# A change to a kernel

A Trainium2 kernel in raw Bass. Each change is traced through the code before it is run; then its result is given, and at the end why.

## The inputs

From the reference program:

~~~python
D_MODEL = 1024
BATCH = 1
SEQ = 2048
DEPTH = 1
EXPAND = 2
D_MIX = EXPAND * D_MODEL
D_CONV = D_MIX // 2
D_GMLP = D_MIX - D_CONV
CONV_GROUPS = 8
CONV_GROUP_DIM = D_CONV // CONV_GROUPS
GMLP_HEADS = 8
GMLP_HEAD_DIM = D_GMLP // GMLP_HEADS
CONV_WIDTH = 31
CONV_HALF = CONV_WIDTH // 2
CHUNK = 128
EPS = 1e-6
D_IN = 3 * D_CONV + 3 * D_GMLP
SPLITS = (D_CONV, 2 * D_CONV, 3 * D_CONV, 3 * D_CONV + D_GMLP, 3 * D_CONV + 2 * D_GMLP)
_first_inputs = first_inputs
_narrow_inputs = first_inputs
D_MIX_2 = D_MODEL
HYENA_WIDTH = D_MIX_2 // 2
POOL_WIDTH = D_MIX_2 - HYENA_WIDTH
HYENA_ORDER = 2
N_DIRECTIONS = 2
SHORT_CONV = 3
FILTER_EMB = 33
FILTER_BANDS = (FILTER_EMB - 1) // 2
FILTER_HIDDEN = 64
FAST_DECAY_PCT = 0.3
SLOW_DECAY_PCT = 1.5
DECAY_TARGET = 1e-2
POOL_WINDOWS = (2, 4, 8, 16)
POOL_GROUP = POOL_WIDTH // len(POOL_WINDOWS)
HYENA_IN = (HYENA_ORDER + 1) * HYENA_WIDTH
PROJ_WIDTH = HYENA_IN + HYENA_WIDTH + 2 * POOL_WIDTH
GRID_W = 64
ATT_HEADS = 8
def setup_inputs(seed=0):
    out = dict(first_inputs(seed))
    for name, value in second_inputs(seed + 1).items():
        if name != "x":
            out[name + "_2"] = value
    for name, value in third_inputs(seed + 2).items():
        if name != "x":
            out[name + "_3"] = value
    return out
def setup_inputs(seed=0):
    import zlib
    import numpy as np
    out = dict(_drawn_inputs(seed))
    spreads = {}
    factors = {'b_out_3': 8.0}
    for name, (base, spread) in spreads.items():
        noise = np.random.default_rng([zlib.crc32(name.encode()), seed]).standard_normal(out[name].shape)
        drawn = base * np.exp(spread * noise) if base else spread * noise
        out[name] = __import__('jax').numpy.asarray(drawn.astype(out[name].dtype))
    for name, factor in factors.items():
        out[name] = (out[name] * factor).astype(out[name].dtype)
    return out
~~~

## The kernel

This version passes the check below. Parts that the changes do not touch are left out, as marked.

~~~python
import math
from contextlib import ExitStack
import numpy as np
import concourse.bass as bass
from concourse import mybir
F32 = mybir.dt.float32
F32R = mybir.dt.float32r
ACT = mybir.ActivationFunctionType
ALU = mybir.AluOpType
AXX = mybir.AxisListType.X
S_LEN = 2048
D = 1024
EPS = 1e-6
TWO_PI = 2 * math.pi
# ... lines 15 to 17 left out
class Sig:
    def __init__(self, c, sem, step, n):
        self.c, self.sem, self.step, self.n, self.at = c, sem, step, n, {}
    def up(self, ev):
        self.n[0] += self.step
        if self.c.counting:
            assert ev not in self.at, ev
            self.at[ev] = self.n[0]
        assert self.at[ev] == self.n[0], ev
        return self.sem, self.step
# ... lines 28 to 31 left out
    def end(self):
        return self.sem, max(self.at.values(), default=0)
class Count:
    def wait_ge(self, sem, value):
        return self
    def then_inc(self, sem, value):
        return self
# ... lines 39 to 47 left out
        self.bank, self.before = {}, {}
# ... lines 49 to 53 left out
        self.before[key] = self.held.get(b)
# ... lines 55 to 59 left out
def make_context(nc, ctx, A):
# ... lines 61 to 70 left out
    def dsig(name, on=None):
        return sig(name, on, 16)
    c.sig, c.dsig = sig, dsig
    c.NF = 52688
    c.pair = ctx.enter_context(nc.sbuf_tensor("pair", [128, 2, 128], mybir.dt.int32))
# ... lines 76 to 85 left out
    def view(name, off, *dims, r=False):
        n = 1
        for d in dims:
            n *= d
        assert off + n <= c.NF, (name, off, dims)
        v = nc.alloc_sbuf_tensor_at(name, [128, n], F32R if r else F32, offset=base + 4 * off, align_bytes=4)[:, :]
        if len(dims) == 2:
            return v.rearrange("p (a b) -> p a b", b=dims[1])
        if len(dims) == 3:
            return v.rearrange("p (a b c) -> p a b c", b=dims[1], c=dims[2])
        return v
    c.view = view
# ... lines 98 to 103 left out
    c.R0 = 1330
# ... lines 105 to 110 left out
    c.Y = nc.dram_tensor("y_tiles", (16, 128, S_LEN), F32, kind="Internal").ap()
    c.GD = nc.dram_tensor("g_tiles", (24, 128, S_LEN), F32, kind="Internal").ap()
    c.const_ld, c.const_ms = dsig("const_ld"), sig("const_ms")
    c.by_act, c.by_dve = sig("bank_read_by_act"), sig("bank_read_by_dve")
# ... lines 115 to 120 left out
    c.row_ld = [dsig(f"row_ld{i}") for i in range(8)]
# ... lines 122 to 124 left out
def take_bank(e, c, key, banks=None):
    banks = banks or c.banks
    p = banks.take(key)
    before = banks.before[key]
    if before is not None:
        e.wait_ge(*emptied(c, before))
    return p
# ... lines 132 to 137 left out
        self.raw = c.view(f"wraw_{blk}", off, 2, 1024)
# ... lines 139 to 150 left out
        dram, col = self.tiles[n]
# ... lines 152 to 175 left out
        tb, j = i // 4, (i % 4) * 128
# ... lines 177 to 184 left out
def out_half(e, c, p, KT, yh, yl, WO, h, before=None):
    for k in range(KT):
        if before is not None:
            before(k)
        wh, wl = WO[:, k, h * 512:(h + 1) * 512], WO[:, k, 1024 + h * 512:1024 + (h + 1) * 512]
        e.matmul(p[:, :], yh(k), wh, start=k == 0, stop=False)
        e.matmul(p[:, :], yh(k), wl, start=False, stop=False)
        t = e.matmul(p[:, :], yl(k), wh, start=False, stop=k == KT - 1)
    return t
# ... lines 194 to 260 left out
    L = S_LEN
# ... lines 262 to 268 left out
    tb = np.stack([2048 - n - 32 * i for n in range(32)])
# ... lines 270 to 286 left out
def window_constants():
# ... lines 288 to 297 left out
    pair = np.stack([same & (s <= t), same & (s >= t)]).astype(np.int32)
# ... lines 299 to 317 left out
    def col(name):
        t, a, n = cols[name]
        return c.pcol[:, t, a:a + n]
# ... lines 321 to 323 left out
    c.cols, c.col, c.convw = cols, col, convw
def b1_layout(c):
    L = c.b1 = K()
    R0, R2, view, take = c.R0, c.R2, c.view, c.take
    param_cols(c)
    L.ss, L.rstd = view("b1_ss", take(16), 16), view("b1_rstd", take(16), 16)
    L.ms, L.cs = view("b1_ms", take(16), 16), view("b1_cs", take(8), 8)
    L.rows = [view(f"b1_x{i}", R0 + 3 * 8192 + i * 1024, 1024) for i in range(8)] + \
             [view(f"b1_x{8 + i}", R2 + 10240 + i * 1024, 1024) for i in range(8)]
    L.wa = view("w_ada", R0, 6, 8, 512)
# ... lines 334 to 336 left out
    L.W = Stream(c, 1, R2, 4, tiles, lambda n: 2 if n > 40 and n % 2 else 1)
    L.srow = view("ada_row", R2 + 2048, 2048)
    L.grow, L.brow = view("gate_row_sb", R2 + 4096, 1024), view("gate_bias", R2 + 5120, 1024)
    L.tmp = view("ht_tmp", R2 + 6144, 4, 512)
    L.junk = view("b1_junk", R2 + 6144, 1024)
    L.praw = view("par_raw", R2 + 8192, 4, 128)
    o = R2 + 10240
    L.AP = [view("conv_in0", o, 2080), view("conv_in1", o + 2080, 2080)]
    L.CV = view("conv_acc", o + 4160, 2048)
    L.sgt = view("b1_sig", o + 6208, 2, 512)
    L.ost = view("b1_ost", o + 7232, 2, 512)
    L.bst = view("v_stats", take(384), 16, 24)
    L.mv, L.rs = view("v_mv", take(32), 16, 2), view("v_rs", take(16), 16)
    L.s2 = view("x1_ss", take(32), 2, 16)
    L.WO = view("wo1", R0, 16, 2048, r=True)
    L.woraw = view("wo1_raw", R2 + 12288, 4, 1024)
    L.LD = view("o1_ld", R2, 4, 1024)
    L.fg, L.gate = view("final_g", R2 + 4096, 1024), view("gate_b", R2 + 5120, 1024)
    L.BT, L.wsT = view("sg_bias", R2 + 6144, 8, 128), view("w_s_t", R2 + 7168, 8, 128)
    p = [R2 + 8192, R2 + 12288]
    L.yh = [view(f"o1_yh{q}", p[q], 2, 1024, r=True) for q in range(2)]
    L.yl = [view(f"o1_yl{q}", p[q] + 2048, 2, 1024, r=True) for q in range(2)]
    L.sq = [view(f"o1_sq{q}", p[q] + 1024, 1024) for q in range(2)]
    L.red = [view(f"o1_red{q}", p[q] + 3072, 256) for q in range(2)]
    L.mu = [view(f"o1_mu{q}", p[q] + 3328, 128) for q in range(2)]
    L.rsd = [view(f"o1_rsd{q}", p[q] + 3456, 128) for q in range(2)]
    L.X, L.T = view("o1_x", R2 + 16384, 1024), view("o1_t", R2 + 17408, 1024)
    L.GR = c.nc.dram_tensor("gate_row", (1024,), F32, kind="Internal").ap()
    L.VR = c.nc.dram_tensor("v_rows", (S_LEN, D), F32, kind="Internal").ap()
    L.slots, n = [], 0
    for ch in range(8):
        L.slots += [("w", n), ("w", n + 1)]
        for tb in range(4):
# ... lines 370 to 374 left out
        for tb in range(4):
# ... lines 376 to 381 left out
    L.conv, jobs = {}, []
    for at, s in enumerate(L.slots):
        many = {"glu": 4, "a": 4, "gate": 4, "bg": 2, "u": 2, "v": 6, "conv": 62}.get(s[0], 0)
        L.conv[at], jobs = jobs[:many], jobs[many:]
        if s[0] == "conv":
            jobs = [(s[1], h, j) for h in range(2) for j in range(31)]
    L.conv_rest = jobs
    L.ostr, L.sgr, L.sg_user = {}, {}, {}
# ... lines 390 to 397 left out
    L.ost_at = {n: s for s, n in L.ostr.items()}
    sig, dsig = c.sig, c.dsig
    L.par_zero, L.par_ld, L.par_tr = sig("par_zero"), dsig("par_ld"), sig("par_turned")
    L.x_ld = [dsig(f"x_ld{q}") for q in range(4)]
    L.ost_out = [dsig(f"b1_out{q}", L.x_ld[q]) for q in range(2)]
    L.wa_ld = [dsig(f"w_ada_ld{q}") for q in range(2)]
    L.brow_ld = dsig("gate_bias_ld")
    L.stat, L.scaled = sig("b1_row_stats"), sig("b1_rows_scaled")
    L.ada, L.ms_done = sig("ada_done"), sig("ada_shift_scale")
    L.gate_st = dsig("gate_row_st")
    L.pads = sig("conv_pads")
    L.conv_step = sig("conv_step")
    L.cv_out = [dsig(f"conv_out{h}") for h in range(2)]
    L.bn = sig("v_stats_done")
    L.wo_ld = [dsig(f"wo_ld{r}") for r in range(4)]
    L.wo_hi, L.wo_lo_dve, L.wo_lo_pool = sig("wo_hi"), sig("wo_lo_dve"), sig("wo_lo_pool")
    c.wo_ld, c.wo_hi, c.wo_lo_dve, c.wo_lo_pool = L.wo_ld, L.wo_hi, L.wo_lo_dve, L.wo_lo_pool
    L.mv_done, L.o_ld, L.c_ld = sig("v_mean_var"), [dsig(f"o1_ld{q}") for q in range(4)], dsig("o1_const_ld")
    L.o_act, L.o_dve, L.o_pool, L.o_pe = sig("o1_act"), sig("o1_dve"), sig("o1_pool"), sig("o1_pe")
    L.xin, L.x1_st = dsig("o1_x_ld"), dsig("x1_st")
def b1_sp(e, c):
    L, A = c.b1, c.A
# ... lines 420 to 453 left out
    L = c.b1
# ... lines 455 to 458 left out
    L = c.b1
# ... lines 460 to 481 left out
    L = c.b1
# ... lines 483 to 485 left out
    L, A, col = c.b1, c.A, c.col
# ... lines 487 to 504 left out
        e.activation(L.junk, L.rows[i], ACT.Square, accum_out=L.ss[:, i:i + 1]).then_inc(*L.stat.up(("sq", i)))
# ... lines 506 to 510 left out
    for tb in range(4):
# ... lines 512 to 532 left out
        elif s[0] in ("glu", "bg"):
# ... lines 534 to 541 left out
        elif s[0] in ("gate", "v"):
# ... lines 543 to 568 left out
def b1_ost_free(e, c, r):
    L = c.b1
    if r >= 2:
        e.wait_ge(*L.ost_out[r % 2][1, r - 2])
        before = L.ost_at[r - 2]
# ... lines 574 to 576 left out
    L = c.b1
# ... lines 578 to 580 left out
    L, A = c.b1, c.A
# ... lines 582 to 629 left out
        e.activation(L.T, L.X, ACT.Square, accum_out=s).then_inc(*L.o_act.up(("xsq", i)))
# ... lines 631 to 634 left out
        e.activation(L.T, L.X, ACT.Square, accum_out=L.s2[:, 1, i:i + 1]).then_inc(*L.o_act.up(("x1sq", i)))
# ... lines 636 to 638 left out
    L, col = c.b1, c.col
# ... lines 640 to 655 left out
    for tb in range(4):
# ... lines 657 to 718 left out
    L = c.b1
# ... lines 720 to 722 left out
    L = c.b1
# ... lines 724 to 760 left out
        e.scalar_tensor_tensor(rsd, p[:, 128:256], 1.0 / D, rsd, ALU.mult, ALU.subtract).then_inc(*c.by_dve.up(("st", i)))
# ... lines 762 to 799 left out
    L = c.b1
    for tb in range(4):
# ... lines 802 to 835 left out
def b1_pe(e, c):
    L = c.b1
# ... lines 838 to 856 left out
    for tb in range(4):
# ... lines 858 to 910 left out
    for i in range(16):
        q = i % 2
        def before(k):
            if k == 0:
                e.wait_ge(*L.o_dve["l0", i])
            if k == 8:
                e.wait_ge(*L.o_pool["l1", i])
            if i == 0:
                e.wait_ge(*(L.wo_lo_pool if k % 2 else L.wo_lo_dve)[1, k])
# ... lines 920 to 933 left out
    for tb in range(4):
# ... lines 935 to 941 left out
def b2_layout(c):
    L = c.b2 = K()
    R0, R2, view, sig, dsig = c.R0, c.R2, c.view, c.sig, c.dsig
# ... lines 945 to 947 left out
    L.W = Stream(c, 2, R2, 3, [(w_in, q * 128) for q in cols], lambda n: 1)
    o = R2 + 8192
    L.rows = view("b2_rows", o, 8, 1024)
    L.B = [view(f"b2_b{i}", o + 2064 * i, 2064) for i in range(4)]
    L.ost = view("b2_ost", o + 8256, 4, 512)
    L.ec = view("edge_counts", o + 10304, 4, 16)
    L.pw = view("pool_w", c.take(512), 4, 128)
    L.slots = []
# ... lines 956 to 977 left out
    L.ostr = {}
# ... lines 979 to 981 left out
    B = c.b1
# ... lines 983 to 1093 left out
def b2_dve(e, c):
# ... lines 1095 to 1109 left out
    for s in L.slots:
        if s[0] == "pool":
# ... lines 1112 to 1122 left out
            cur, nxt, lo, hi, d = L.B[2], L.B[3], 1, 2063, 1
            for m in range(g):
# ... lines 1125 to 1127 left out
                cur, nxt, lo, hi, d = nxt, cur, lo + d, hi - d, 2 * d
# ... lines 1129 to 1210 left out
def hy_layout(c):
# ... lines 1212 to 1233 left out
    B = c.b1
# ... lines 1235 to 1416 left out
def hy_dve(e, c):
# ... lines 1418 to 1422 left out
    hi = float(np.float32(6.28125))
    mid = float(np.float32(TWO_PI - 6.28125))
    lo = float(np.float32(TWO_PI - 6.28125 - float(np.float32(TWO_PI - 6.28125))))
# ... lines 1426 to 1696 left out
def o2_pool(e, c):
# ... lines 1698 to 1720 left out
    for i in range(16):
# ... lines 1722 to 1725 left out
        X = L.X[:, i % 2, :]
# ... lines 1727 to 1729 left out
def o2_pe(e, c):
# ... lines 1731 to 1747 left out
    for i in range(16):
        q = i % 2
        def before(k):
            if k == 0:
                e.wait_ge(*L.yl_done[i])
            if i == 0:
                e.wait_ge(*(c.wo_lo_pool if k % 2 else c.wo_lo_dve)[2, k])
        for h in range(2):
            p = take_bank(e, c, ("out", 2, i, h))
            out_half(e, c, p, 8, lambda k: L.yh[q][:, k * 128:(k + 1) * 128], lambda k: L.yl[q][:, k * 128:(k + 1) * 128],
                     L.WO, h, before if h == 0 else None).then_inc(*L.o_pe.up((i, h)))
# ... lines 1759 to 1765 left out
def b3_layout(c):
    L = c.b3 = K()
    view, sig, dsig, R0 = c.view, c.sig, c.dsig, c.R0
# ... lines 1769 to 1776 left out
    L.WO, L.WOraw = view("wo3", R0, 8, 2048, r=True), view("wo3_raw", R0, 8, 2048)
    o = al(2048)
    L.rows, L.QC, L.KC = view("x2_rows_sb", o, 2, 1024), view("chain_q", o, 2, 512), view("chain_kv", o + 1024, 2, 512)
    o = at[0]
    L.OST, L.RQ = view("b3_ost", al(1536), 3, 512), view("rec_q", al(512), 512)
# ... lines 1782 to 1788 stand in the diff
    L.QD, L.KD, L.KE, L.QE = (view(f"rec_{n}", al(m * 256), m, 256) for n, m in (("qd", 2), ("kd", 2), ("ke", 2), ("qe", 4)))
    L.K32 = [view(f"rec_k32_{d}", al(512), 2, 256) for d in range(2)]
# ... lines 1791 to 1793 left out
    L.lb, L.SB = view("o3_shift", o + 1024, 1024), view("chain_s", o + 2048, 8, 128)
# ... lines 1795 to 1808 left out
    def dram(name, *shape):
        return c.nc.dram_tensor(name, shape, F32, kind="Internal").ap()
# ... lines 1811 to 1818 left out
    H, B1, B2 = c.hy, c.b1, c.b2
# ... lines 1820 to 1824 left out
    L.pool0 = sig("b3_zeros", B1.pads)
# ... lines 1826 to 1829 left out
    L.qe_st, L.kv_st, L.o_st = [dsig(f"chain_q_st{i}") for i in range(4)], [dsig(f"chain_kv_st{i}") for i in range(2)], [dsig(f"rec_o_st{i}") for i in range(2)]
    L.vis_ld, L.v_ld = [dsig(f"att_ld{i}", H.b_ld[i]) for i in range(2)], [dsig(f"att_v_ld{i}", H.k_ld[i]) for i in range(2)]
    L.sg_ld, L.y_st = [dsig(f"att_gate_ld{i}", H.b_ld[2 + i]) for i in range(2)], [dsig(f"att_y_st{i}", H.dec_ld[i]) for i in range(2)]
    L.a_pe, L.a_act, L.a_dve, L.b_pe, L.b_dve = sig("att_pe"), sig("att_act"), sig("att_dve"), sig("bias_flipped"), sig("bias_masked")
    L.ch_ld, L.fo_ld = [dsig(f"chain_ld{i}", H.a_ld[i]) for i in range(2)], [dsig(f"fin_ld{i}", s) for i, s in enumerate(H.a_ld[2:4] + H.u_ld[0:2])]
# ... lines 1835 to 1841 stand in the diff
    L.tiles, slots, pre, post = [], [], {}, {}
    def before(s, *step):
        pre.setdefault(s, []).append(step)
    def after(s, *step):
        post.setdefault(s, []).append(step)
    def col(kind, i, column):
        L.tiles.append((kind, i, column))
        slots.append([("col", len(L.tiles) - 1, tb, kind, i)])
    def pair(kind, q, column):
        n = len(L.tiles)
        assert n % 2 == 0
# ... lines 1853 to 1886 stand in the diff
        n = units[0][1]
        last[n] = s
# ... lines 1889 to 1891 left out
    for n in range(144):
        u = slots[last[n]][0]
        L.last_unit[n] = u
        if n >= 4:
            after(last[n - 4], "ld", n)
            before(last[n - 4] + 2, "split", n)
    L.begin = [36 * tb for tb in range(4)]
# ... lines 1899 to 1908 stand in the diff
        if d:
            after(e + 2, "qst", n)
            after(e + 4, "kvst", n)
# ... lines 1912 to 1921 stand in the diff
        L.first_step.setdefault(v, m)
        L.last_step[v] = m
    L.avs = [(v, a) for v, (pr, groups, g0, g1) in enumerate(L.visits) for a in groups]
    def att_at(m, s):
        v, a, j = L.steps[m]
        after(s, "qk", m)
        before(s + 1, "div", m)
        after(s + 1, "turn", m)
        after(s + 2, "val", m)
        if j == 0:
            before(s, "sg", L.avs.index((v, a)))
        if j == 3:
            if where.get(m + 1) == s:
                after(s + 2, "att_o", L.avs.index((v, a)))
            else:
                before(s + 3, "att_o", L.avs.index((v, a)))
    for pr in range(4):
        after(5 + 6 * pr, "bias_ld", pr)
# ... lines 1940 to 1989 stand in the diff
            L.order += [("turn_x", 4 * (s // 36) + j) for j in range(4)]
        if s < 144:
            L.order += slots[s]
            if s + 6 in L.begin:
                L.order += [("row_ld", 4 * ((s + 6) // 36) + j) for j in range(2)]
# ... lines 1995 to 2001 stand in the diff
            L.ostr[u] = len(L.ostr)
    L.put_of = {}
# ... lines 2004 to 2007 left out
def levels(L, n):
    tb, hd, d, h_ = L.units[n]
    s, out = n % 2, []
    for B, X in ((128, L.X[0]), (64, L.X[1]), (32, L.X[2])):
# ... lines 2012 to 2030 left out
def b3_sp(e, c):
# ... lines 2032 to 2035 left out
    def ld(n):
# ... lines 2037 to 2041 left out
    def row_ld(i):
# ... lines 2043 to 2060 left out
    def visit(v):
        pr, groups, g0, g1 = L.visits[v]
# ... lines 2063 to 2122 left out
    for s in L.order:
# ... lines 2124 to 2161 left out
        elif k == "ost":
# ... lines 2163 to 2165 left out
            e.dma_start(L.OD[hd][:, 512 * tb:512 * tb + 512], L.O[:, b % 2, :]).then_inc(*L.o_st[b % 2].up(b))
        elif k == "wo":
            if s[1] == 0:
                e.wait_ge(*L.done[L.last_unit[143]])
            if s[1] >= 4:
                e.wait_ge(*L.wo_hi[s[1] - 4])
            e.dma_start(L.WOraw[:, s[1], 1024:2048], A["w_out_3"][0][s[1] * 128:(s[1] + 1) * 128, :]).then_inc(*L.wo_ld[s[1] % 4].up(("wo", s[1])))
        elif k == "ch_ld":
# ... lines 2174 to 2176 left out
            if n < 2:
                for q in range(4):
                    e.wait_ge(*L.qe_st[q].end())
                for q in range(2):
                    e.wait_ge(*L.kv_st[q].end())
                    e.wait_ge(*L.o_st[q].end())
            else:
                e.wait_ge(*L.ch_pe[n - 2])
                e.wait_ge(*L.ch_dve[n - 2, 0])
            e.dma_start(L.QC[:, n % 2, :], L.QED[hd][:, sl]).then_inc(*L.ch_ld[n % 2].up((n, "q")))
            e.dma_start(L.KC[:, n % 2, :], L.KVD[hd][:, sl]).then_inc(*L.ch_ld[n % 2].up((n, "kv")))
        elif k == "fin_ld":
            n = s[1]
            tb, hd = chain_unit(n)
            sl = slice(512 * tb, 512 * tb + 512)
            if n >= 4:
# ... lines 2193 to 2198 stand in the diff
        elif k == "fin2":
            for n in (s[1] - 1, s[1]):
                tb, hd = chain_unit(n)
                e.wait_ge(*L.fin_d[n, 1])
                e.dma_start(c.Y[4 + hd][:, 512 * tb:512 * tb + 512], L.FO[n % 4]).then_inc(*L.ry_st[n % 4].up(n))
        elif k == "o_const":
            e.wait_ge(*L.r_pe[63, "out", 1])
            for q in range(3):
                e.wait_ge(*L.ost_st[q].end())
# ... lines 2208 to 2234 stand in the diff
    L, b_in = c.b3, c.col("b_in_3")
    for s in b2_done(c):
        e.wait_ge(*s)
    def split(n):
        e.wait_ge(*L.w_ld[n % 4][n])
        e.activation(L.W[:, n % 4, 0:1024], L.Wraw[:, n % 4, 1024:2048], ACT.Copy).then_inc(*L.hi.up(n))
# ... lines 2241 to 2247 left out
    def unit(u):
        n, tb, kind, i = u[1:5]
        if kind == "f":
# ... lines 2251 to 2254 left out
            e.activation(L.FG[:, d, :], L.pb[u][:, :], ACT.Sigmoid, bias=b_in[:, 20 + 4 * d + hd:21 + 4 * d + hd]).then_inc(*c.by_act.up(u))
        elif kind in ("rg", "ag"):
# ... lines 2257 to 2260 left out
            e.activation(L.OST[:, r % 3, :], L.pb[u][:, :], ACT.Silu, bias=b_in[:, b:b + 1]).then_inc(*c.by_act.up(u))
# ... lines 2262 to 2285 left out
    for s in L.order:
# ... lines 2287 to 2305 left out
        elif k == "prod":
# ... lines 2307 to 2310 left out
            e.activation(L.AT[:, n % 2, :], L.ra["prod", n][:, 0:256], ACT.Copy).then_inc(*L.r_act.up((n, "at")))
        elif k == "state":
            n = s[1]
            if L.units[n][2]:
# ... lines 2315 to 2317 left out
                e.activation(L.KVS[:, n % 2, :], L.rb["kv", n][:, 256:512], ACT.Copy).then_inc(*c.by_act.up(("kv", n)))
        elif k == "out":
            n = s[1]
            tb, hd, d, h = L.units[n]
            if d and h:
                b = 4 * tb + hd
                e.wait_ge(*L.r_pe[n, "out", 1])
                if b >= 2:
                    e.wait_ge(*L.o_st[b % 2][b - 2])
                e.activation(L.O[:, b % 2, :], L.ob["o", b][:, :], ACT.Copy).then_inc(*c.by_act.up(("o", b)))
        elif k == "qk":
            m = s[1]
            x, st = L.E[:, m % 4, 0:128 * len(step_bias(L, m)[1])], L.st[:, m % 4, :]
            e.wait_ge(*L.a_dve["max", m])
            e.activation(x, x, ACT.Exp, bias=st[:, 0:1], accum_out=st[:, 1:2]).then_inc(*L.a_act.up(("exp", m)))
        elif k == "turn":
            m = s[1]
            w = 128 * len(step_bias(L, m)[1])
            e.wait_ge(*L.a_pe["turn", m])
# ... lines 2337 to 2347 stand in the diff
            if n >= 2:
                e.wait_ge(*L.fin_d[n - 2, 1])
# ... lines 2350 to 2352 left out
        elif k == "fin2":
            for n in (s[1] - 1, s[1]):
                e.wait_ge(*L.fin_p[n])
                e.activation(L.NF[:, n % 2, :], L.fb["fin", n][:, :], ACT.Ln, scale=1.0 / 128, bias=c.eps).then_inc(*c.by_act.up(("fin", n)))
            for n in (s[1] - 1, s[1]):
                e.wait_ge(*c.by_act["fin", n])
# ... lines 2359 to 2366 stand in the diff
            e.wait_ge(*L.o_dve["mv", i])
            e.activation(v, L.sto[:, i % 2, 13:14], ACT.Ln, bias=L.eps5).then_inc(*L.o_act.up((i, 0)))
            e.wait_ge(*L.o_act[i, 0])
            e.activation(v, v, ACT.Exp, scale=-0.5).then_inc(*L.o_act.up((i, 1)))
def before_hd(tb, hd):
    return (tb, hd - 1) if hd else (tb - 1, 3)
def b3_dve(e, c):
# ... lines 2374 to 2378 left out
    for d, nm in enumerate(("lb_fwd_logits_3", "lb_bwd_logits_3")):
        l, a = c.col(nm), 32 * d
        m, e0, e1, lo = (L.lbv[:, a + 4 * i:a + 4 * i + 4] for i in range(4))
        e.tensor_tensor(m, l[:, 0:4], l[:, 4:8], ALU.max).then_inc(*L.bound_d.up((d, "max")))
        e.wait_ge(*L.bound_d[d, "max"])
        e.tensor_tensor(e0, l[:, 0:4], m, ALU.subtract).then_inc(*L.bound_d.up((d, "sub0")))
        e.tensor_tensor(e1, l[:, 4:8], m, ALU.subtract).then_inc(*L.bound_d.up((d, "sub")))
# ... lines 2386 to 2390 left out
        e.tensor_tensor(lo, e0, m, ALU.mult).then_inc(*L.bound_d.up((d, "lo")))
        e.wait_ge(*L.bound_d[d, "lo"])
        e.tensor_scalar(L.lbv[:, a + 16:a + 20], lo, -1.0, 1.0, ALU.mult, ALU.add).then_inc(*L.bound_d.up((d, "span")))
# ... lines 2394 to 2440 left out
    def element(n):
# ... lines 2442 to 2459 left out
        end = v3(bb, 128)[:, :, 127:128].to_broadcast([128, 2, 128])
# ... lines 2461 to 2469 left out
    def state(n):
# ... lines 2471 to 2485 left out
    def bias(pr):
# ... lines 2487 to 2496 left out
    for s in L.order:
# ... lines 2498 to 2534 left out
        elif k == "qk":
# ... lines 2536 to 2538 left out
            x, st = L.E[:, m % 4, 0:128 * len(gs)], L.st[:, m % 4, :]
            e.wait_ge(*L.a_pe["qk", m])
            if m >= 4:
                e.wait_ge(*L.a_pe["turn", m - 4])
            else:
                e.wait_ge(*L.rd_st[0])
            e.scalar_tensor_tensor(x, L.ab["qk", m][:, 0:128 * len(gs)], 64 ** -0.5, L.BT[:, v % 2, bs], ALU.mult, ALU.add).then_inc(*c.by_dve.up(("qk", m)))
            e.wait_ge(*c.by_dve["qk", m])
            e.tensor_reduce(st[:, 0:1], x, AXX, ALU.max, negate=True).then_inc(*L.a_dve.up(("max", m)))
        elif k == "div":
            m = s[1]
            x, st = L.E[:, m % 4, 0:128 * len(step_bias(L, m)[1])], L.st[:, m % 4, :]
            e.wait_ge(*L.a_act["exp", m])
            e.reciprocal(st[:, 2:3], st[:, 1:2]).then_inc(*L.a_dve.up(("rec", m)))
            e.wait_ge(*L.a_dve["rec", m])
            e.tensor_scalar(x, x, st[:, 2:3], None, ALU.mult).then_inc(*L.a_dve.up(("div", m)))
        elif k == "att_o":
            w = s[1]
            v, a = L.avs[w]
            m = L.first_step[v] + 4 * (a - L.visits[v][1][0]) + 3
            e.wait_ge(*L.a_pe["val", m])
            e.wait_ge(*L.sg_ld[w % 2][w])
            if w >= 2:
                e.wait_ge(*L.y_st[w % 2][w - 2])
# ... lines 2563 to 2573 stand in the diff
            chain_state(e, c, n, tb, hd)
        elif k == "ch_o":
            n = s[1]
            e.wait_ge(*L.ch_pe[n])
            e.wait_ge(*L.fo_ld[n % 4][n, "gate"])
            e.tensor_tensor(L.FO[n % 4], L.FO[n % 4], L.cb["chain", n][:, :], ALU.add).then_inc(*c.by_dve.up(("chain", n)))
        elif k == "fin2":
            for n in (s[1] - 1, s[1]):
                hd, yo = n % 4, L.FO[n % 4]
                e.wait_ge(*L.fin_a[n, "rs"])
# ... lines 2584 to 2609 stand in the diff
    return first_of(at // 4, hd) + at % 4 // 2
def chain_state(e, c, n, tb, hd):
    L = c.b3
    e.wait_ge(*L.ch_ld[n % 2][n, "kv"])
    if n == 0:
        e.wait_ge(*L.r_pe[63, "out", 1])
        for q in L.qe_st:
            e.wait_ge(*q.end())
    for m in range(4):
        j, k = 3 - m, 4 * (n // 4) + m
        to, now, kv = chain_slot(L, hd, k + 1), chain_slot(L, hd, k), L.KC[:, n % 2, (3 - m) * 128:(4 - m) * 128]
        if k == 0:
            e.tensor_copy(to, kv).then_inc(*L.ch_dve.up((n, 1)))
        else:
            e.wait_ge(*state_in(L, n, m))
            e.scalar_tensor_tensor(to, now, L.decb[:, 4 * tb + hd, j:j + 1], kv, ALU.mult, ALU.add).then_inc(*L.ch_dve.up((n, (m + 1) % 4)))
# ... lines 2626 to 2630 left out
def b3_pool(e, c):
# ... lines 2632 to 2638 left out
    def split(n):
        e.wait_ge(*L.hi[n])
        e.tensor_tensor(L.W[:, n % 4, 1024:2048], L.Wraw[:, n % 4, 1024:2048], L.W[:, n % 4, 0:1024], ALU.subtract).then_inc(*L.lo.up(n))
    for n in range(4):
        split(n)
    for s in L.order:
# ... lines 2645 to 2647 left out
        elif k == "el":
            n = s[1]
            k = inputs_of(L, n)[1]
            for lv, (B, x, kd, qs, ks) in enumerate(levels(L, n)):
                e.wait_ge(*L.r_act[n, "k", lv])
                e.tensor_tensor(kd[:, :, ks], kd[:, :, ks], v3(k, B)[:, :, ks], ALU.mult).then_inc(*L.r_pool.up((n, lv)))
            for name, t in (("kd", L.KD), ("ke", L.KE)):
# ... lines 2655 to 2677 stand in the diff
        e.wait_ge(*s)
    def turn_x(i):
        for g in range(2):
            p = take_bank(e, c, ("x", i, g), L.pb)
            e.wait_ge(*L.row_ld[i % 2][i])
# ... lines 2683 to 2685 left out
    def unit(u):
        n, tb = u[1:3]
        p = take_bank(e, c, u, L.pb)
        e.wait_ge(*c.by_dve["x", 4 * tb + 3, 1])
        s = n % 4
        if u[0] == "col":
            e.wait_ge(*L.lo[n])
# ... lines 2693 to 2697 left out
        else:
            e.wait_ge(*L.lo[n + 1])
# ... lines 2700 to 2737 left out
    def state(n):
# ... lines 2739 to 2767 left out
    def values(m):
        v, a, j = L.steps[m]
        pr, groups, g0, g1 = L.visits[v]
# ... lines 2771 to 2783 left out
    for s in L.order:
# ... lines 2785 to 2802 left out
        elif k == "qk":
            m = s[1]
            v, a, j = L.steps[m]
            pr, groups, g0, g1 = L.visits[v]
# ... lines 2807 to 2810 left out
            e.matmul(p[:, 0:128 * len(gs)], L.QB[v % 2][:, 4 * (a - groups[0]) + j, :],
                     L.AK[:, v % 2, 4 * (gs[0] - g0):4 * (gs[-1] - g0 + 1), COL0[j]:COL0[j] + 32], start=True, stop=True).then_inc(*L.a_pe.up(("qk", m)))
        elif k == "turn":
# ... lines 2814 to 2818 left out
            t.then_inc(*L.a_pe.up(("turn", m)))
        elif k == "val":
            values(s[1])
        elif k == "chain":
# ... lines 2823 to 2825 left out
            if n == 0:
                e.wait_ge(*c.by_dve["prod", 63])
            e.wait_ge(*L.ch_ld[n % 2][n, "kv"])
# ... lines 2829 to 2835 left out
            t.then_inc(*L.ch_pe.up(n))
        elif k == "fin":
            n = s[1]
            p = take_bank(e, c, ("fin", n), L.fb)
# ... lines 2840 to 2844 left out
        elif k == "o":
            i, h = s[1:]
            def before(k):
# ... lines 2848 to 2856 stand in the diff
def sp_program(e, c):
    b1_sp(e, c)
# ... lines 2859 to 2946 left out
~~~

## The check

Each version is built for the chip and then run in the instruction-level simulator with its race detector on. The run must end, and the outputs must be finite and agree with the reference within bounds. A version can fail by a data race, a semaphore race, a deadlock, NaN or inf, wrong values, a read of memory that it has not written, or a refusal by the build. The simulator fills memory that was never written with NaN and refuses most reads of bytes that still belong to an earlier tile.

## Change 1, to the kernel above

~~~diff
--- before.py
+++ after.py
@@ -1782,7 +1782,8 @@
     L.KK, L.BB, L.WB = view("rec_k", al(1024), 2, 512), view("rec_b", al(1024), 2, 512), view("rec_w", al(512), 512)
     L.FG, L.VH = view("rec_f", al(1024), 2, 512), view("rec_v", al(2048), 4, 512)
     L.reset, L.vb = view("scan_reset", al(512), 512), view("value_bias", al(1024), 2, 512)
-    L.Y2, L.Y2raw = view("o3_y", o, 2, 2048, r=True), view("o3_y_raw", o, 2, 2048)
+    at_y = [o, o + 2048, R0 + 16384]
+    L.Y2, L.Y2raw = [view(f"o3_y{i}", a, 2048, r=True) for i, a in enumerate(at_y)], [view(f"o3_y_raw{i}", a, 2048) for i, a in enumerate(at_y)]
     L.XO, L.bo, L.lg = view("o3_x", o + 4096, 3, 1024), view("o3_bias", o + 7168, 1024), view("o3_gain", o + 8192, 1024)
     o = at[0]
     L.X = [view(f"rec_x{i}", al(512), 2, 256) for i in range(3)]
@@ -1835,7 +1836,7 @@
     L.ry_st = [dsig(f"rec_y_st{i}", s) for i, s in enumerate(H.k_ld[2:4] + [H.g_ld, c.ost_out[3]])]
     L.ch_pe, L.ch_dve, L.fin_a, L.fin_p, L.fin_d = sig("chain_pe"), sig("chain_dve"), sig("fin_act"), sig("fin_pe"), sig("fin_dve")
     L.wo_ld, L.wo_hi, L.wo_lo = [dsig(f"wo3_ld{i}", L.w_ld[i]) for i in range(4)], sig("wo3_hi"), sig("wo3_lo")
-    L.c3_ld, L.y_ld, L.x_ld = dsig("o3_const_ld", B1.wa_ld[1]), [dsig(f"o3_y_ld{i}") for i in range(2)], [dsig(f"o3_x_ld{i}") for i in range(3)]
+    L.c3_ld, L.y_ld, L.x_ld = dsig("o3_const_ld", B1.wa_ld[1]), [dsig(f"o3_y_ld{i}") for i in range(2)] + [dsig("o3_y_ld2", L.row_ld[0])], [dsig(f"o3_x_ld{i}") for i in range(3)]
     L.out_st = [dsig(f"out_st{i}") for i in range(3)]
     L.o_pe, L.o_dve, L.o_act, L.o_pool = sig("o3_pe", B2.o_pe), sig("o3_dve", B2.o_dve), sig("o3_act", B2.o_act), sig("o3_pool", B2.o_pool)
 def b3_order(L):
@@ -1853,34 +1854,47 @@
         L.tiles.extend([(kind, q, column), (kind, q, column + 1)])
         slots.extend([[("row", n, tb, kind, q, 2 * t)] for t in range(2)])
     rq = {}
+    def forget(hd):
+        col("f", (hd, 0), 20 + hd)
+        col("f", (hd, 1), 24 + hd)
+        rq[tb, hd] = len(slots)
+        col("rq", hd, 16 + hd)
+    aq = []
     for tb in range(4):
-        for q in range(2):
-            pair("i", q, 28 + 2 * q)
-        for hd in range(4):
-            col("f", (hd, 0), 20 + hd)
-            col("f", (hd, 1), 24 + hd)
-            rq[tb, hd] = len(slots)
-            col("rq", hd, 16 + hd)
-            if tb < 3:
-                for kind, column in (("rg", 32), ("ag", 12), ("aq", 0), ("ak", 4)):
+        if tb < 3:
+            for hd in range(4):
+                if hd == 0 and tb == 0:
+                    for q in range(2):
+                        pair("i", q, 28 + 2 * q)
+                forget(hd)
+                col("rg", hd, 32 + hd)
+                if hd == 0 and tb:
+                    for q in range(2):
+                        pair("i", q, 28 + 2 * q)
+                for kind, column in (("ag", 12), ("aq", 0), ("ak", 4)):
                     col(kind, hd, column + hd)
-            elif hd < 2:
-                if hd == 0:
-                    col("rg", hd, 32 + hd)
-                pair("v", hd, 8 + 2 * hd)
-                if hd == 1:
-                    col("rg", hd, 32 + hd)
-                col("ak", hd, 4 + hd)
-            else:
-                col("rg", hd, 32 + hd)
-                for kind, i, column in ((("ak", 2, 6), ("ak", 3, 7), ("aq", 0, 0)) if hd == 2 else (("aq", 1, 1), ("aq", 2, 2), ("aq", 3, 3))):
-                    col(kind, i, column)
-        if tb < 3:
             for q in range(2):
                 pair("v", q, 8 + 2 * q)
         else:
             for i in range(4):
-                col("ag", i, 12 + i)
+                col("ak", i, 4 + i)
+            for q in range(2):
+                pair("v", q, 8 + 2 * q)
+            for q in range(2):
+                pair("i", q, 28 + 2 * q)
+            for d in range(2):
+                col("f", (0, d), 20 + 4 * d)
+            for hd in range(4):
+                rq[tb, hd] = len(slots)
+                col("rq", hd, 16 + hd)
+                aq.append(len(slots))
+                col("aq", hd, hd)
+                col("ag", hd, 12 + hd)
+                if hd < 3:
+                    col("f", (hd + 1, 0), 21 + hd)
+                col("rg", hd, 32 + hd)
+                if hd < 3:
+                    col("f", (hd + 1, 1), 25 + hd)
     assert len(slots) == 144 and len(L.tiles) == 144
     last = {}
     for s, units in enumerate(slots):
@@ -1899,10 +1913,10 @@
     L.units = [(tb, hd, d, h) for tb in range(4) for hd in range(4) for d in range(2) for h in range(2)]
     for n, (tb, hd, d, h) in enumerate(L.units):
         r = rq[tb, hd]
-        e = r + (1, 2, 4, 5)[2 * d + h]
+        e = r + ((1, 2, 3, 4) if tb == 3 else (1, 2, 4, 5))[2 * d + h]
         if d == 0 and h == 0:
             before(r, "log", tb, hd)
-        before(e, "el", n)
+        (after if tb == 3 else before)(e, "el", n)
         after(e + 2, "prod", n)
         after(e + 3, "state", n)
         after(e + 4, "out", n)
@@ -1912,10 +1926,10 @@
         if d and h:
             after(e + 5, "ost", n)
     L.visits = []
-    for groups in ([0], [1, 2], [3, 4], [7], [5, 6]):
-        for pr in range(4):
-            g0, g1 = max(groups[0] - 1, 0), min(groups[-1] + 1, 7)
-            L.visits.append((pr, groups, g0, g1))
+    sets = [(pr, groups) for groups in ([0], [1, 2], [3, 4]) for pr in range(4)] + [(pr, groups) for pr in range(4) for groups in ([7], [5, 6])]
+    for pr, groups in sets:
+        g0, g1 = max(groups[0] - 1, 0), min(groups[-1] + 1, 7)
+        L.visits.append((pr, groups, g0, g1))
     L.steps = [(v, a, j) for v, (pr, groups, g0, g1) in enumerate(L.visits) for a in groups for j in range(4)]
     L.first_step, L.last_step = {}, {}
     for m, (v, a, j) in enumerate(L.steps):
@@ -1940,50 +1954,49 @@
         after(9 + 6 * pr, "bias", pr)
         after(11 + 6 * pr, "bias_st", pr)
     where = {}
-    for m, (v, a, j) in enumerate(L.steps):
-        g = v // 4
-        k = m - (0, 16, 48, 80, 96)[g]
-        if g == 0:
-            s = 36 + 3 + 2 * k
-        elif g < 3:
-            s = 36 * (g + 1) + 3 + k
+    for m in range(len(L.steps)):
+        if m < 16:
+            where[m] = 36 + 3 + 2 * m
+        elif m < 48:
+            where[m] = 72 + 3 + m - 16
+        elif m < 80:
+            where[m] = 108 + 3 + (m - 48) // 2
         else:
-            s = 147 + k // 2 if g == 3 else 155 + 2 * k // 3
-        where[m] = s
-    for v in range(len(L.visits)):
-        s = where[L.first_step[v]] - 5
-        if v % 4 == 0:
-            s += 3 if v // 4 < 4 else 0
-        after(max(s, where[L.last_step[v - 2]] + 2 if v >= 2 else 0), "visit", v)
+            where[m] = 128 + (m - 80) // 2
+    for v, (pr, groups, g0, g1) in enumerate(L.visits):
+        ready = (36, 72, 108)[v // 4] if v < 12 else aq[pr] + 1
+        after(max(ready + 1, where[L.first_step[v]] - 6, where[L.last_step[v - 2]] + 2 if v >= 2 else 0), "visit", v)
     for m in range(len(L.steps)):
         att_at(m, where[m])
-    t0 = 144
     for k in range(8):
-        after(t0 + k // 4, "wo", k)
-    for q, tb in enumerate(range(3, -1, -1)):
-        for hd in range(4):
-            n, s = 4 * q + hd, t0 + 1 + 4 * q + hd
-            after(s - 2 if n >= 2 else s, "ch_ld", n)
-            after(s - 2 if n in (2, 3) else s if n < 2 else t0 + 4 * q - 4 + (hd | 1) + 5, "fin_ld", n)
-            after(s + 1, "chain", n)
-            after(s + 2, "ch_o", n)
-            after(s + 3, "fin", n)
-            if n % 2:
-                after(s + 4, "fin2", n)
-    o0 = t0 + 19
-    L.seq = [15, 14] + list(range(9, -1, -1)) + [13, 12, 11, 10]
-    after(o0 - 2, "o_const")
+        after(144 if k < 4 else 148, "wo", k)
+    for k in range(0, 8, 4):
+        before(148 if k < 4 else 152, "wo_split", k)
+    c0 = 150
+    for n in range(16):
+        s = c0 + n
+        after(s - 1 if n >= 2 else c0, "ch_ld", n)
+        after(s + 1 - n % 2 if n >= 4 else c0, "fin_ld", n)
+        after(s + 1, "chain", n)
+        after(s + 2, "ch_o", n)
+        after(s + 3, "fin", n)
+        if n % 2:
+            after(s + 4, "fin2", n)
+    o0 = c0 + 11
+    after(o0 - 3, "o_const")
     for i in range(16):
         s = o0 + 2 * i
         after(s - 4, "y_ld", i)
-        before(s - 2, "y_split", i)
+        before(s - 1, "y_split", i)
+        after(s - 3, "x_ld", i)
         after(s, "o", i, 0)
         after(s + 1, "o", i, 1)
         after(s + 2, "o_end", i)
+        after(s + 3, "o_st", i)
     end = max(max(pre), max(post)) + 1
     L.order = []
     rank = {"split": 0, "log": 1, "div": 2, "el": 3, "sg": 4, "y_split": 5, "att_o": 1.5,
-            "ld": 0, "val": 1, "turn": 2, "qk": 3, "bias": 4, "out": 5, "state": 6, "prod": 7, "chain": 8, "ch_o": 9, "o": 10, "o_end": 11}
+            "ld": 0, "val": 1, "turn": 2, "qk": 3, "bias": 4, "out": 0.3, "state": 0.4, "prod": 0.5, "ch_o": 8, "chain": 9, "o": 10, "o_end": 11, "fin_ld": 22, "y_ld": 23, "o_st": 24, "x_ld": 25, "ch_ld": 26}
     for s in range(end):
         L.order += sorted(pre.get(s, []), key=lambda x: rank.get(x[0], 20))
         if s in L.begin:
@@ -1995,7 +2008,7 @@
             L.order += [("put", u) for u in (slots[s - 1] if s else [])]
         if s == 144:
             L.order += [("put", u) for u in slots[143]]
-        L.order += sorted(post.get(s, []), key=lambda x: rank.get(x[0], 20))
+        L.order += sorted(post.get(s, []), key=lambda x: 30 if x[0] == "el" else rank.get(x[0], 20))
     L.ostr = {}
     for u in L.order:
         if u[0] in ("col", "row") and u[3] in ("aq", "ak", "ag", "rg", "v"):
@@ -2193,6 +2206,8 @@
                 e.wait_ge(*L.ry_st[n % 4][n - 4])
             else:
                 e.wait_ge(*L.r_pe[63, "out", 1])
+                for q in L.o_st:
+                    e.wait_ge(*q.end())
             e.dma_start(L.FO[n % 4], L.OD[hd][:, sl]).then_inc(*L.fo_ld[n % 4].up((n, "o")))
             stored((tb, "rg", hd))
             e.dma_start(L.GF[:, n % 4, :], c.GD[16 + hd][:, sl]).then_inc(*L.fo_ld[n % 4].up((n, "gate")))
@@ -2208,27 +2223,36 @@
             for n, dst in (("b_out_3", L.bo), ("ln_gain_3", L.lg), ("ln_bias_3", L.lb)):
                 e.dma_start(dst, row(A, n).partition_broadcast(128)).then_inc(*L.c3_ld.up(n))
         elif k == "y_ld":
-            i = s[1]
-            if i >= 2:
-                e.wait_ge(*L.o_pe[i - 2, 1])
-            it = L.seq[i]
+            i, it = s[1], 15 - s[1]
+            b = y_buffer(i)
+            if i == 6:
+                e.wait_ge(*L.ch_pe[15])
+                e.wait_ge(*L.ch_dve[15, 0])
+            elif i >= 2:
+                e.wait_ge(*L.o_pe[i - 2 if i < 6 else i - 3, 1])
             if it < 4:
                 for q in L.ry_st:
                     e.wait_ge(*q.end())
+            else:
+                for n in range(12 - 4 * (it // 4), 16 - 4 * (it // 4)):
+                    e.wait_ge(*L.ry_st[n % 4][n])
             for w in att_needed(L, it):
                 e.wait_ge(*L.y_st[w % 2][w])
-            e.dma_start(L.Y2raw[:, i % 2, 1024:2048].rearrange("p (k t) -> p k t", k=8), c.Y[0:8, :, it * 128:(it + 1) * 128].rearrange("k p t -> p k t")) \
-                .then_inc(*L.y_ld[i % 2].up(i))
+            e.dma_start(L.Y2raw[b][:, 1024:2048].rearrange("p (k t) -> p k t", k=8), c.Y[0:8, :, it * 128:(it + 1) * 128].rearrange("k p t -> p k t")) \
+                .then_inc(*L.y_ld[b].up(i))
+        elif k == "x_ld":
+            i, it = s[1], 15 - s[1]
             if i >= 3:
                 e.wait_ge(*L.out_st[i % 3][i - 3])
             e.dma_start(L.XO[:, i % 3, :], c.X2[it * 128:(it + 1) * 128, :]).then_inc(*L.x_ld[i % 3].up(i))
-        elif k == "o_end":
-            i = s[1]
-            e.wait_ge(*L.o_pool["y", i])
-            it = L.seq[i]
+        elif k == "o_st":
+            i, it = s[1], 15 - s[1]
+            e.wait_ge(*L.o_dve["n", i])
             e.dma_start(c.out[it * 128:(it + 1) * 128, :], L.XO[:, i % 3, :]).then_inc(*L.out_st[i % 3].up(i))
     for s in L.out_st:
         e.wait_ge(*s.end())
+def y_buffer(i):
+    return i % 2 if i < 6 else (i - 4) % 3
 def att_needed(L, i):
     return [w for w, (v, a) in enumerate(L.avs) if a == i // 2]
 def b3_act(e, c):
@@ -2337,11 +2361,10 @@
             if m >= 3:
                 e.wait_ge(*L.a_pe["val", m - 3])
             e.activation(L.PT[:, m % 3, 0:w], L.ab["turn", m][:, 0:w], ACT.Copy).then_inc(*c.by_act.up(("turn", m)))
-        elif k == "wo":
-            if s[1] % 4 == 3:
-                for q in range(s[1] - 3, s[1] + 1):
-                    e.wait_ge(*L.wo_ld[q % 4]["wo", q])
-                    e.activation(L.WO[:, q, 0:1024], L.WOraw[:, q, 1024:2048], ACT.Copy).then_inc(*L.wo_hi.up(q))
+        elif k == "wo_split":
+            for q in range(s[1], s[1] + 4):
+                e.wait_ge(*L.wo_ld[q % 4]["wo", q])
+                e.activation(L.WO[:, q, 0:1024], L.WOraw[:, q, 1024:2048], ACT.Copy).then_inc(*L.wo_hi.up(q))
         elif k == "fin":
             n = s[1]
             e.wait_ge(*c.by_dve["chain", n])
@@ -2359,8 +2382,9 @@
                 e.activation(L.NF[:, n % 2, :], L.NF[:, n % 2, :], ACT.Exp, scale=-0.5).then_inc(*L.fin_a.up((n, "rs")))
         elif k == "y_split":
             i = s[1]
-            e.wait_ge(*L.y_ld[i % 2][i])
-            e.activation(L.Y2[:, i % 2, 0:1024], L.Y2raw[:, i % 2, 1024:2048], ACT.Copy).then_inc(*L.o_act.up(("hi", i)))
+            b = y_buffer(i)
+            e.wait_ge(*L.y_ld[b][i])
+            e.activation(L.Y2[b][:, 0:1024], L.Y2raw[b][:, 1024:2048], ACT.Copy).then_inc(*L.o_act.up(("hi", i)))
         elif k == "o_end":
             i = s[1]
             v = L.sto[:, i % 2, 14:15]
@@ -2563,11 +2587,6 @@
             to = "p (r j q) -> p r j q"
             e.tensor_tensor(L.YS[:, w % 2, :].rearrange(to, r=4, j=4), c.P[4][:, 256 * (w % 2):256 * (w % 2) + 256].rearrange("p (j r q) -> p r j q", j=4, r=4),
                             L.SG[:, w % 2, :].rearrange(to, r=4, j=4), ALU.mult).then_inc(*c.by_dve.up(("att_o", w)))
-        elif k == "wo":
-            if s[1] % 4 == 3:
-                for q in range(s[1] - 3, s[1] + 1, 2):
-                    e.wait_ge(*L.wo_hi[q])
-                    e.tensor_tensor(L.WO[:, q, 1024:2048], L.WOraw[:, q, 1024:2048], L.WO[:, q, 0:1024], ALU.subtract).then_inc(*c.wo_lo_dve.up((3, q)))
         elif k == "chain":
             n = s[1]
             tb, hd = 3 - n // 4, n % 4
@@ -2584,26 +2603,34 @@
                 e.scalar_tensor_tensor(yo, yo, gain[:, hd:hd + 1], L.NF[:, n % 2, :], ALU.mult, ALU.mult).then_inc(*L.fin_d.up((n, 0)))
                 e.wait_ge(*L.fin_d[n, 0])
                 e.tensor_tensor(yo, yo, L.GF[:, n % 4, :], ALU.mult).then_inc(*L.fin_d.up((n, 1)))
+        elif k == "o_const":
+            e.wait_ge(*L.c3_ld["ln_bias_3"])
+            e.tensor_scalar(L.bo, L.bo, 2.0 ** -0.25, None, ALU.mult).then_inc(*L.o_dve.up("bias"))
         elif k == "y_split":
             i = s[1]
             e.wait_ge(*L.o_act["hi", i])
-            e.tensor_tensor(L.Y2[:, i % 2, 1024:2048], L.Y2raw[:, i % 2, 1024:2048], L.Y2[:, i % 2, 0:1024], ALU.subtract).then_inc(*L.o_dve.up(("lo", i)))
+            y, raw = L.Y2[y_buffer(i)], L.Y2raw[y_buffer(i)]
+            e.tensor_tensor(y[:, 1024:2048], raw[:, 1024:2048], y[:, 0:1024], ALU.subtract).then_inc(*L.o_dve.up(("lo", i)))
         elif k == "o":
             i, h = s[1:]
             X, sl = L.XO[:, i % 3, :], slice(512 * h, 512 * h + 512)
             e.wait_ge(*L.o_pe[i, h])
-            e.wait_ge(*L.x_ld[i % 3][i])
+            e.wait_ge(*L.o_pool["bias", i])
             e.scalar_tensor_tensor(X[:, sl], X[:, sl], 2.0 ** 0.25, L.pb["out", 3, i, h][:, :], ALU.mult, ALU.add).then_inc(*c.by_dve.up(("out", 3, i, h)))
         elif k == "o_end":
             i = s[1]
             X, st = L.XO[:, i % 3, :], L.sto[:, i % 2, :]
-            e.wait_ge(*L.o_pool["bias", i])
+            e.wait_ge(*c.by_dve["out", 3, i, 1])
             for h in range(2):
                 e.bn_stats(st[:, 6 * h:6 * h + 6], X[:, h * 512:(h + 1) * 512]).then_inc(*L.o_dve.up(("st", i, h)))
             e.wait_ge(*L.o_dve["st", i, 1])
             e.bn_aggr(st[:, 12:14], st[:, 0:12]).then_inc(*L.o_dve.up(("mv", i)))
+            e.wait_ge(*L.o_dve["mv", i])
+            e.wait_ge(*L.c3_ld["ln_bias_3"])
+            e.scalar_tensor_tensor(X, X, st[:, 12:13], L.lg, ALU.subtract, ALU.mult).then_inc(*L.o_dve.up(("c", i)))
+            e.wait_ge(*L.o_dve["c", i])
             e.wait_ge(*L.o_act[i, 1])
-            e.tensor_scalar(X, X, st[:, 12:13], st[:, 14:15], ALU.subtract, ALU.mult).then_inc(*L.o_dve.up(("n", i)))
+            e.scalar_tensor_tensor(X, X, st[:, 14:15], L.lb, ALU.mult, ALU.add).then_inc(*L.o_dve.up(("n", i)))
 def rq_unit(L, tb, hd):
     return next(u for u in L.order if u[0] == "col" and u[2:5] == (tb, "rq", hd))
 def chunk_unit(hd, at):
@@ -2655,23 +2682,16 @@
                 v = t[:, n % 2, :]
                 e.wait_ge(*L.r_act[n, "qd" if name == "kd" else "ke"])
                 e.tensor_tensor(v, v, k, ALU.mult).then_inc(*L.r_pool.up((n, name)))
-        elif k == "wo":
-            if s[1] % 4 == 3:
-                for q in range(s[1] - 2, s[1] + 1, 2):
-                    e.wait_ge(*L.wo_hi[q])
-                    e.tensor_tensor(L.WO[:, q, 1024:2048], L.WOraw[:, q, 1024:2048], L.WO[:, q, 0:1024], ALU.subtract).then_inc(*c.wo_lo_pool.up((3, q)))
-        elif k == "o" and s[2] == 1:
+        elif k == "wo_split":
+            for q in range(s[1], s[1] + 4):
+                e.wait_ge(*L.wo_hi[q])
+                e.tensor_tensor(L.WO[:, q, 1024:2048], L.WOraw[:, q, 1024:2048], L.WO[:, q, 0:1024], ALU.subtract).then_inc(*c.wo_lo_pool.up((3, q)))
+        elif k == "x_ld":
             i = s[1]
-            e.wait_ge(*c.by_dve["out", 3, i, 1])
-            e.wait_ge(*L.c3_ld["ln_bias_3"])
+            e.wait_ge(*L.x_ld[i % 3][i])
+            if i == 0:
+                e.wait_ge(*L.o_dve["bias"])
             e.tensor_tensor(L.XO[:, i % 3, :], L.XO[:, i % 3, :], L.bo, ALU.add).then_inc(*L.o_pool.up(("bias", i)))
-        elif k == "o_end":
-            i = s[1]
-            X = L.XO[:, i % 3, :]
-            e.wait_ge(*L.o_dve["n", i])
-            e.tensor_tensor(X, X, L.lg, ALU.mult).then_inc(*L.o_pool.up(("g", i)))
-            e.wait_ge(*L.o_pool["g", i])
-            e.tensor_tensor(X, X, L.lb, ALU.add).then_inc(*L.o_pool.up(("y", i)))
 def b3_pe(e, c):
     L = c.b3
     for s in b2_done(c):
@@ -2848,9 +2868,9 @@
                 if k == 0:
                     e.wait_ge(*L.o_dve["lo", i])
                 if i == 0:
-                    e.wait_ge(*(c.wo_lo_pool if k % 2 else c.wo_lo_dve)[3, k])
-            p = take_bank(e, c, ("out", 3, i, h), L.pb)
-            out_half(e, c, p, 8, lambda k: L.Y2[:, i % 2, k * 128:(k + 1) * 128], lambda k: L.Y2[:, i % 2, 1024 + k * 128:1024 + (k + 1) * 128],
+                    e.wait_ge(*c.wo_lo_pool[3, k])
+            p, y = take_bank(e, c, ("out", 3, i, h), L.pb), L.Y2[y_buffer(i)]
+            out_half(e, c, p, 8, lambda k: y[:, k * 128:(k + 1) * 128], lambda k: y[:, 1024 + k * 128:1024 + (k + 1) * 128],
                      L.WO, h, before if h == 0 else None).then_inc(*L.o_pe.up((i, h)))
 def value_unit(L, tb, hd, t):
     return next(u for u in L.order if u[0] == "row" and u[2:] == (tb, "i", hd // 2, t))
~~~

### Trace

1. The hunks in order.
   - Y2/Y2raw become three buffers, the third at `R0 + 16384`.
   - `y_ld` gains a third semaphore on `L.row_ld[0]`.
   - The column order is rewritten (`forget`, tb 3 reordered, `aq` list).
   - tb 3 units sit at r+1..r+4, with `el` moved after the slot.
   - Visits are regrouped: the last eight go per pair.
   - `where`, the visit times, the chain (c0=150), the o phase (o0=161) and the ranks all change.
   - SP: an `o_st` wait in `fin_ld`; y_ld, x_ld and o_st are split.
   - ACT gets `wo_split` and buffers by `y_buffer`.
   - DVE loses its wo share, scales `bo`, and does the whole layer norm.
   - Pool takes all wo low parts and the bias.
   - PE waits on the Pool signal alone.

2. Third buffer. wo3 spans R0..R0+16384, so the buffer begins right after it. `y_buffer` gives 0,1,0,1,0,1 for i=0..5, then 2,0,1,2 for 6..9 and 2 for 15. Reuse: i=7 takes buffer 0, last used by 4, and waits `o_pe[4,1]`; i=8 waits 5; i=9 waits 6. For i=6 the code waits `ch_pe[15]` and `ch_dve[15, 0]`. Those are the last readers of chain_q and chain_kv, which fill exactly 2048 words at the `al(2048)` after WO. The allocator's start is left out, but these waits fit that placement. `ch_dve` (15,0) is the m=3 increment, so it is the last KC read.

3. Buffers 0 and 1, first loads. Buffer 0 lies over OST (1536) and RQ; buffer 1 lies over KK and BB. y_ld 0 falls at step 157, before `o_const` at 158 with its `ost_st` end waits. Is an OST store still open? The last stores are aq3, ag3 and rg3 of tb 3. `fin_ld` 3 at step 150 calls `stored((tb, "rg", hd))`, and y_ld 0 waits `y_st` for every group-7 visit, pair 3 included, which needs aq3 and ag3 loaded back. Every OST slot is drained. RQ, KK and BB readers precede `r_pe[63,"out",1]`, awaited at step 150 by SP.

4. Tile count. tb 0: 4+28+4=36. tb 1 starts at 36: f, f, rq, rg, then pairs from tile 40, even. The v pairs start at 68. tb 3: ak 108-111, v 112-115, i 116-119, f 120-121, rq 122, aq 123, ag 124, f 125, rg 126, f 127, then rq at 128, 134, 140; rg3 lands on 143. The asserts of 144 and of even n hold. Weight splits at `last[n-4] + 2` precede each use: a pair's second tile n+1 is split at slot s-1.

5. Values moved behind rq in tb 1 and 2. i slots are r+2..r+5, each written into VH at its own slot; state 0 runs at e+3=r+4 and state 1 at r+5, after the first pair's slots at r+2 and r+3. Does the i unit overwrite live VH? tb 0's last out is at 27+5+4=36, and tb 1's first i slot is at 40. For tb 3, the last out of tb 2 is at 108 and the first i slot at 116. The exact wait in that write is left out, but the order is now looser.

6. tb 3 recurrence. Step r+3 holds prod 0, then el 2 (key 30); r+4 holds state 0, prod 1, el 3. The earlier sequence was el 2 before state 0 and prod 1, then el 3: the same. prod n precedes el n+2, so the two-slot KD/KE reuse does not close a cycle. Log 4 is at r+6, after el 3 at r+4.

7. Visits. Pair 0's group 7 has ready = 123+1, so its visit is at step 125; ag is slot 124, put at 125 before the post list. First steps are at 128. v=13 lands on max(125,124,128)=128 with steps at 130; v=19 on 147 with steps at 148. Last step m=127 is at 151, att_o at 154. Times never go down. SG: w starts at 128, w+2 at 132, where att_o w ranks 1.5 against sg 4. PT: `turn` m waits `val` m-3; for odd m both sit in one step and val ranks first.

8. Output weights. k<4 load at 144; ACT and Pool split at pre 148; k>=4 load at post 148 after `wo_hi[k-4]`; split at pre 152. Pool raises `wo_lo_pool` for all eight q in order, and PE waits `c.wo_lo_pool[3, k]`. Removing the DVE share takes only its own waits.

9. SP blocking as a deadlock question. y_ld 2 at 161 waits `o_pe[0,1]`, PE step 162. Ahead of that PE runs chain 11, loaded by ch_ld 11 at SP step 160. Its earlier ch_o 9 needs fin_ld 9 at 159, whose `ry_st` 5 store is fin2 (rank 20) in step 159, before fin_ld (22). y_ld 4 at 165 waits `o_pe[2,1]` at 166; chain 15 there has ch_ld 15 from 164, and fin_ld 14 and 15 precede y_ld in step 165. x_ld i and o_st i-3 share step o0+2i-3 with o_st 24 before x_ld 25. No cycle appears.

10. Recurrent tiles awaited by y_ld. it=15 gives n=0..3, stored by step 157, rank 20 before 23. it=11 gives 4..7; it=7 gives 8..11, stored by 165 against 173; it<4 takes the ends, stored by 169 against 181. ry_st n+4 is issued only after fin_ld n+4 waited n, so the counts are not mixed. The new `o_st` waits in fin_ld replace the order formerly given by ch_ld, now ranked later; the last ost is at 149.

11. XO, bo, lg, lb. `o_const` (158, rank 20) precedes x_ld 0 (25). DVE waits `c3_ld["ln_bias_3"]`, the full count of three loads, before scaling bo; Pool i=0 waits `o_dve["bias"]`. (X + bo·2^-0.25)·2^0.25 + p equals X·2^0.25 + bo + p. DVE `o` waits the Pool bias; x_ld i waits `out_st` i-3.

12. Layer norm. bn_stats waits `by_dve` of half 1; `c` waits mv and the constants; `n` waits c and ACT's rstd. (X-mu)·g·rstd+lb is the wanted form. The sto slot i%2 is rewritten by ACT only after mv i+2, whose count includes n i. Operands are SBUF, with one PSUM input in `o`; Pool touches no PSUM, which the Trainium skill forbids.

13. Weighing. No fault was followed to an end. The riskiest new access is y_ld 6 into `R0 + 16384`, closed by `e.wait_ge(*L.ch_pe[15])` and `e.wait_ge(*L.ch_dve[15, 0])`; what remains open is the omitted layout lines and the omitted waits of the recurrence under the new column order. The forecast is a pass.

Verdict before the run: it passes the check (chance of passing: 80 in 100).

### Result

The version passed the check. It also gave the right result on a Trainium2 chip.

## Why change 1 passed

A near version deadlocked:

~~~text
DeadlockException: Deadlock detected!
simulate(): machine quiescent with 13 timeline(s) still parked — deadlock:
  Core 0: SP waits for an instruction of its own.
  Core 0: SP is stuck at I-27437 (EventSemaphore, just before kernel.py:2241): hy_gate_ld (Sem194) is 128 and must be >= 144. SP I-27446 (DMACopy, kernel.py:2218) would add 16, but comes 7 instructions after this wait, on the same engine; 3 more instructions would add to it.
  Core 0: PL is stuck at I-43365 (EventSemaphore, just before kernel.py:2694): o3_x_ld0 (Sem246) is 0 and must be >= 16. SP I-27464 (DMACopy, kernel.py:2247) would add 16, but comes 18 instructions after I-27437, where SP is
~~~

From that version to this one:

~~~diff
--- before.py
+++ after.py
@@ -1983,5 +1983,5 @@
         if n % 2:
             after(s + 4, "fin2", n)
-    o0 = c0 + 10
+    o0 = c0 + 11
     after(o0 - 3, "o_const")
     for i in range(16):
~~~

The place that decides it is the first `y_ld`. It reads row tile 15, so SP first runs `e.wait_ge(*L.ry_st[n % 4][n])` for n = 0..3. Those stores are issued by SP itself in `fin2`, the last pair at `after(s + 4, "fin2", n)`: for n = 3 that is c0 + 7 = 157.

With `o0 = c0 + 11`, `after(s - 4, "y_ld", i)` puts y_ld 0 at 157 too. `fin2` has the default rank 20 and `"y_ld": 23`, so the stores come first. Later groups have slack: stores by 161, 165 and 169 against loads at 165, 173 and 181.

With `o0 = c0 + 10`, y_ld 0 falls at 156, ahead of that pair. SP then waits on a signal that only its own later instruction raises. The message fits: `hy_gate_ld` is `H.g_ld`, reused as `ry_st[2]`. Its missing 16 comes from an SP DMACopy 7 instructions later, and 3 more would add. That makes four, as n = 2, 6, 10, 14 do, so the missing one is n = 2. Pool's wait on `o3_x_ld0` follows, since x_ld 0 is queued behind.

The deciding rule, that an engine held at its wait cannot reach its own later increment, comes from the message.

The trace in hindsight. The forecast was right. Step 10 decided it: "it=15 gives n=0..3, stored by step 157, rank 20 before 23" is the order whose loss hangs the near version. It did not say that the margin is zero steps. Step 9 sought SP cycles only from y_ld 2 on.



Step 13 named y_ld 6 into the third buffer as riskiest; the near run broke at y_ld 0 instead. Steps 2, 3 and 5 leaned on unprinted lines: the allocator's start, `stored` and the visit loads, and the wait before the VH write. The pass and the chip run settle those doubts for this version's outcome.

To carry over. When a schedule offset moves a load that waits for stores issued on the same queue, compute the step and the rank of the last such store and of the first such load, and check that the store comes earlier in the queue.
